# A change to a kernel

A Trainium2 kernel in raw Bass. Each change is traced through the code before it is run; then its result is given, and at the end why.

## The inputs

From the reference program:

~~~python
D_MODEL = 1024
BATCH = 1
SEQ = 1024
DEPTH = 1
DEC_BATCH = 8
DEC_SEQ = 1
PAST_LEN = 8192
PAGE_SIZE = 128
D_MLSTM = D_MODEL // 2
N_HEADS = 4
DK = D_MLSTM // N_HEADS
DV = DK
CHUNK = 128
D_CONV = D_MODEL - D_MLSTM
CONV_W = 31
D_IN = 4 * D_MLSTM + 2 * N_HEADS + 2 * D_CONV
N_GROUPS = 4
EXP_PER_GROUP = 8
N_EXPERTS = N_GROUPS * EXP_PER_GROUP
TOP_K = 2
D_EXPERT = 256
EPS = 1e-6
kernel_name = "hymba_mlstm_conformer_hiermoe_step"
_drawn_inputs = setup_inputs
def setup_inputs(seed: int = 0) -> dict:
    key = jax.random.key(seed)
    ks = jax.random.split(key, 32)
    f32 = jnp.float32
    def nrm(k, shape, scale):
        return jax.random.normal(k, shape, f32) * scale
    return {
        "x_prompt": nrm(ks[0], (BATCH, SEQ, D_MODEL), 1.0),
        "x_sample": nrm(ks[1], (DEC_BATCH, DEC_SEQ, D_MODEL), 1.0),
        "c_prompt": nrm(ks[2], (BATCH, D_MODEL), 1.0),
        "c_sample": nrm(ks[3], (DEC_BATCH, D_MODEL), 1.0),
        "state_mlstm_C": nrm(ks[4], (DEPTH, DEC_BATCH, N_HEADS, DK, DV), 0.1),
        "state_mlstm_n": nrm(ks[5], (DEPTH, DEC_BATCH, N_HEADS, DK), 0.1),
        "state_mlstm_m": nrm(ks[6], (DEPTH, DEC_BATCH, N_HEADS), 1.0),
        "cache_conv": nrm(ks[7], (DEPTH, DEC_BATCH, CONV_W - 1, D_CONV), 0.5),
        "w_ada": nrm(ks[8], (DEPTH, D_MODEL, 6 * D_MODEL), 0.5 * D_MODEL ** -0.5),
        "b_ada": nrm(ks[9], (DEPTH, 6 * D_MODEL), 0.02),
        "norm1_g": 1.0 + nrm(ks[10], (DEPTH, D_MODEL), 0.05),
        "w_in": nrm(ks[11], (DEPTH, D_MODEL, D_IN), D_MODEL ** -0.5),
        "b_igate": nrm(ks[12], (DEPTH, N_HEADS), 0.1),
        "b_fgate": 3.0 + nrm(ks[13], (DEPTH, N_HEADS), 0.5),
        "mh_norm_g": 1.0 + nrm(ks[14], (DEPTH, N_HEADS, DV), 0.05),
        "w_dw": nrm(ks[15], (DEPTH, CONV_W, 1, D_CONV), CONV_W ** -0.5),
        "b_dw": nrm(ks[16], (DEPTH, D_CONV), 0.02),
        "conv_ln_g": 1.0 + nrm(ks[17], (DEPTH, D_CONV), 0.05),
        "conv_ln_b": nrm(ks[18], (DEPTH, D_CONV), 0.02),
        "w_out": nrm(ks[19], (DEPTH, D_MODEL, D_MODEL), D_MODEL ** -0.5),
        "norm2_g": 1.0 + nrm(ks[20], (DEPTH, D_MODEL), 0.05),
        "w_grp_router": nrm(ks[21], (DEPTH, D_MODEL, N_GROUPS), D_MODEL ** -0.5),
        "b_grp_router": nrm(ks[22], (DEPTH, N_GROUPS), 0.01),
        "w_exp_router": nrm(ks[23], (DEPTH, D_MODEL, N_EXPERTS), D_MODEL ** -0.5),
        "b_exp_router": nrm(ks[24], (DEPTH, N_EXPERTS), 0.01),
        "w_gate": nrm(ks[25], (DEPTH, N_EXPERTS, D_MODEL, D_EXPERT), D_MODEL ** -0.5),
        "w_up": nrm(ks[26], (DEPTH, N_EXPERTS, D_MODEL, D_EXPERT), D_MODEL ** -0.5),
        "w_down": nrm(ks[27], (DEPTH, N_EXPERTS, D_EXPERT, D_MODEL), D_EXPERT ** -0.5),
        "final_g": 1.0 + nrm(ks[28], (D_MODEL,), 0.05),
    }
def setup_inputs(seed=0):
    import zlib
    import numpy as np
    out = dict(_drawn_inputs(seed))
    spreads = {}
    factors = {'mh_norm_g': 5.838,
     'b_dw': 6.632,
     'conv_ln_g': 6.049,
     'conv_ln_b': 8.0,
     'norm2_g': 3.067,
     'b_grp_router': 8.0,
     'b_exp_router': 8.0}
    for name, (base, spread) in spreads.items():
        noise = np.random.default_rng([zlib.crc32(name.encode()), seed]).standard_normal(out[name].shape)
        drawn = base * np.exp(spread * noise) if base else spread * noise
        out[name] = __import__('jax').numpy.asarray(drawn.astype(out[name].dtype))
    for name, factor in factors.items():
        out[name] = (out[name] * factor).astype(out[name].dtype)
    return out
~~~

## The kernel

This version passes the check below. Parts that the changes do not touch are left out, as marked.

~~~python
from contextlib import ExitStack
import concourse.bass as bass
from concourse import mybir
F32 = mybir.dt.float32
F32R = mybir.dt.float32r
BF16 = mybir.dt.bfloat16
I32 = mybir.dt.int32
ALU = mybir.AluOpType
ACT = mybir.ActivationFunctionType
AXX = mybir.AxisListType.X
P = 128
D = 1024
KD = D // P
T = 1024
NC_ = T // P
S = 8
NT = NC_ + 1
NTOK = T + S
TW = NTOK // 3
H = 4
DH = 128
# ... lines 22 to 26 left out
DIN = 4 * H * DH + 2 * H + 2 * CB * P
EPS = 1e-6
QK = DH ** -0.5
ACC = (6, 7, 6)
TAPS1 = 11
U0, GB0, Q0, K0, V0, O0 = 0, 4, 8, 12, 16, 20
NZ = 24
VA = DH + 2
NG, EPG, NE, FE = 4, 8, 32, 256
NR = NG + NE
# ... lines 37 to 46 left out
STEPS = {
# ... lines 48 to 50 left out
    "DVE": (
        "modr_zero dve_consts lists_zero c9T_ready u_ready rows_in sB_ready conv_sum centred "
        "conv_scaled snew_ready sh_ready ssq_ready feats_ready mlstm_done stage1_over gmax_ready "
        "ediff_ready mask_ready sidx_ready nov_ready glists_ready experts_go experts_done"),
    "ACT": (
        "csilu softplus_ready srow_ready squares crstd_ready vtok_ready conv_done nnew_ready "
        "srstd_ready gexp_ready eexp_ready g2b_ready"),
# ... lines 58 to 63 left out
        self.eng, self.sem, self.n, self.base = eng, sem, 0, None
# ... lines 65 to 77 left out
def build(nc, x_prompt, x_sample, c_prompt, c_sample, C0, n0, m0, cache, w_ada, b_ada, norm1_g, w_in,
          b_ig, b_fg, mh_g, w_dw, b_dw, cln_g, cln_b, w_out, norm2_g, w_grp, b_grp, w_er, b_er,
          w_gate, w_up, w_down, final_g,
          y_p, y_s, C_p, n_p, m_p, conv_p, C_s, n_s, m_s, conv_s):
# ... lines 82 to 88 left out
    with ExitStack() as ctx:
        sems = {}
        def sem(name):
            if name not in sems:
                sems[name] = ctx.enter_context(nc.semaphore(name))
            return sems[name]
        def step(name):
            return sem("steps_" + STEP[name][0])
        def after(name):
            return STEP[name][1]
        def once(name):
            return step(name), after(name)
# ... lines 101 to 112 left out
        ps = ctx.enter_context(nc.psum_tensor("ps", [P, 8, 512], F32))
# ... lines 114 to 129 left out
        logits = sb(ctx, "logits", [P, NT, NR])
# ... lines 131 to 181 left out
        wr = sb(st1, "wr", [P, KD, NR])
        rbias = sb(st1, "rbias", [P, NR])
        bcv = sb(st1, "bcv", [P, 3, D])
        sm = sb(st1, "sm", [P, 12, S * H])
        ntok = sb(st1, "ntok", [S * H, DH])
        vtok = sb(st1, "vtok", [S, H * DH])
        utail = sb(st1, "utail", [PAD, CB * P])
        usam = sb(st1, "usam", [S, CB * P])
        kw = sb(st1, "kw", [P, H, DH])
# ... lines 191 to 196 left out
        hn = sb(st1, "hn", [P, H, DH])
# ... lines 198 to 210 left out
        h2T = sb(st1, "h2T", [P, KD, P])
# ... lines 212 to 254 left out
        C0_CONV = 4 * H * DH + 2 * H
# ... lines 256 to 258 left out
        def u_at(blk, w, n):
            return z[:, U0 + blk, w:w + n]
# ... lines 261 to 270 left out
        TAILS, MEAN, YB, BB = 4, 6, 6, (6, 0)
        def c0(b, h):
            return z[:, U0 + b // 2, ((b % 2) * H + h) * DH:((b % 2) * H + h + 1) * DH]
        def bcs(i):
            return z[0:S, U0 + i, 0:D]
# ... lines 276 to 305 left out
        def act_rest(act, chain):
# ... lines 307 to 313 left out
            act.activation(z[:, U0:U0 + CB, PAD:ZW], z[:, GB0:GB0 + CB, PAD:ZW], ACT.Square).then_inc(step("squares"), 1)
# ... lines 315 to 327 left out
            def broadcasts(k, out):
                for i in range(3):
                    act.wait_ge(sem("bcv_ps"), 3 * k + i + 1)
                    n = (P, S)[k]
                    act.activation(out(i), ps[0:n, BB[k]:BB[k] + 2, :].rearrange("p b n -> p (b n)"), ACT.Copy)\
                       .then_inc(sem("bcv_ready"), 1)
            def sample_stage(c):
# ... lines 335 to 337 left out
                if c == 2:
                    act.wait_ge(step("nnew_ps"), after("nnew_ps"))
                    act.activation(ntok[:, :], ps[0:S * H, 1, 128:128 + DH], ACT.Copy).then_inc(step("nnew_ready"), 1)
                if c in (2, 3):
                    act.wait_ge(step("qc_ps"), after("qc_ps"))
                    for b in range(4 * c - 8, 4 * c - 4):
                        for h in range(H):
                            act.activation(c0(b, h), c0(b, h), ACT.Copy, scale=sB[:, h, 1, b:b + 1])\
                               .then_inc(sem("c0_scaled"), 1)
                if c == 3:
                    act.wait_ge(step("svar_ps"), after("svar_ps"))
                    chain(act.activation(sm[:, 8, :], ps[:, 0, 384:416], ACT.Ln, bias=epst[:, :], scale=1.0 / DH))
                    act.activation(sm[:, 8, :], sm[:, 8, :], ACT.Exp, scale=-0.5).then_inc(step("srstd_ready"), 1)
                if c == NC_ - 1:
                    act.wait_ge(sem("c_out"), 64)
                    broadcasts(1, bcs)
            def tile_stats(i, n):
                act.wait_ge(sem("x2_ready"), i + 1)
                b = i % 2
                chain(act.activation(h2[0:n, :], x2[0:n, b, :], ACT.Square, accum_out=ssq[0:n, b, 0:1]))
                chain(act.activation(ssq[0:n, b, 1:2], ssq[0:n, b, 0:1], ACT.Ln, bias=epst[0:n, :], scale=1.0 / D))
                act.activation(ssq[0:n, b, 1:2], ssq[0:n, b, 1:2], ACT.Exp, scale=-0.5).then_inc(sem("rs2_ready"), 1)
            def tile_h2T(i, n):
                act.wait_ge(sem("h2T_ps"), i + 1)
                if i:
                    act.wait_ge(sem("lg_ps"), i)
                act.activation(h2T[:, :, 0:n],
                               ps[:, 6:8, :].rearrange("p a (k n) -> p (a k) n", k=4)[:, :, 0:n], ACT.Copy)\
                   .then_inc(sem("h2T_ready"), 1)
            for c in range(NC_):
                act.wait_ge(sem("w_ps"), c + 1)
                if c:
                    act.wait_ge(sem("kw_ready"), c)
                for h in range(H):
                    act.activation(wx[:, h, :], ps[:, 1, h * P:(h + 1) * P], ACT.Exp, bias=rowsT[:, c, 32 + h:33 + h])\
                       .then_inc(sem("wx_ready"), 1)
                act.wait_ge(sem("v_ps"), c + 1)
                if c:
# ... lines 376 to 389 stand in the diff
                    sample_stage(c)
                act.wait_ge(sem("var_ready"), c + 1)
                chain(act.activation(lst[:, 2, :], bag[:, :, 1], ACT.Ln, bias=epst[:, :]))
                act.activation(lst[:, 3, :], lst[:, 2, :], ACT.Exp, scale=-0.5).then_inc(sem("hrstd_ready"), 1)
                if c == 0:
                    conv_swish()
                else:
                    sample_stage(c)
                if c:
                    tile_stats(c - 1, P)
            tile_h2T(NC_ - 2, P)
            tile_stats(NC_ - 1, P)
            tile_h2T(NC_ - 1, P)
            tile_stats(NC_, S)
            tile_h2T(NC_, S)
            moe_act(act, chain)
        def dve_rest(dve, chain):
            def signal(name):
                chain.wait()
                dve.memset(mark(), 0.0).then_inc(step(name) if name in STEP else sem(name), 1)
            dve.wait_ge(step("rowsT_ps"), after("rowsT_ps"))
            for g in range(2):
                chain.last(dve.tensor_copy(rowsT[:, 4 * g:4 * g + 4, :],
                                           ps[:, 6 + g, 0:4 * 72].rearrange("p (c r) -> p c r", c=4)[:, :, 0:68]))
            chain.last(dve.tensor_copy(dec[:, :, :], ps[:, 6, 300:300 + H * NC_].rearrange("p (h c) -> p h c", h=H)))
            chain.last(dve.tensor_copy(sB[:, :, :, :], ps[:, 7, 300:300 + H * 3 * S].rearrange("p (h f b) -> p h f b", h=H, f=3)))
            signal("sB_ready")
            zc = z[:, GB0:GB0 + CB, :]
            dve.wait_ge(step("cT_ps"), after("cT_ps"))
            for g in range(2):
                chain.last(dve.tensor_copy(
                    cT[:, :, 4 * g:4 * g + 4, 0:PAD],
                    ps[:, 2 + g, 0:4 * 4 * PAD].rearrange("p (k b w) -> p k b w", k=CB, b=4)))
            chain(dve.tensor_copy(cT[:, :, :, PAD], z[:, U0:U0 + CB, SC:ZW]))
# ... lines 424 to 445 left out
            chain.last(dve.memset(vaug[:, :, DH:DH + 1], 1.0))
            chain.last(dve.memset(vaug[:, :, DH + 1:VA], 0.0))
# ... lines 448 to 453 left out
            def sample_stage(c):
# ... lines 455 to 457 left out
                    dve.wait_ge(step("n0T_ps"), after("n0T_ps"))
                    n0v = ps[:, 0, 0:S * H].rearrange("p (b h) -> p h b", h=H)
                    chain.last(dve.tensor_tensor(hb(sm[:, 0, :]), q, k, ALU.mult))
                    chain.last(dve.tensor_tensor(hb(sm[:, 1, :]), n0v, q, ALU.mult))
                    chain.last(dve.tensor_copy(hb(sm[:, 2, :]), n0v))
                    chain(dve.scalar_tensor_tensor(out=hb(sm[:, 9, :]), in0=k, scalar=QK, in1=w_, op0=ALU.mult, op1=ALU.mult))
                    chain(dve.tensor_tensor(hb(sm[:, 10, :]), hb(sm[:, 2, :]), ai, ALU.mult))
                    chain(dve.tensor_tensor(sm[:, 11, :].rearrange("p (b h) -> p h b", h=H), hb(sm[:, 10, :]),
                                            hb(sm[:, 9, :]), ALU.add))
                    signal("snew_ready")
                if c == 1:
                    dve.wait_ge(step("qc_ps"), after("qc_ps"))
                    dots = ps[:, 0, 256:320].rearrange("p (f h b) -> p f h b", f=2, h=H)
                    chain.last(dve.scalar_tensor_tensor(out=hb(sm[:, 3, :]), in0=dots[:, 0], scalar=QK, in1=w_,
                                                        op0=ALU.mult, op1=ALU.mult))
                    chain.last(dve.tensor_tensor(hb(sm[:, 4, :]), dots[:, 1], ai, ALU.mult))
                    chain(dve.tensor_tensor(hb(sm[:, 6, :]), ps[:, 1, 64:96].rearrange("p (h b) -> p h b", h=H), ai, ALU.mult))
                    chain.last(dve.tensor_tensor(hb(sm[:, 7, :]), hb(sm[:, 3, :]), v, ALU.mult))
                    chain(dve.tensor_tensor(sm[:, 4, :], sm[:, 4, :], sm[:, 3, :], ALU.add))
                    chain(dve.scalar_tensor_tensor(out=sm[:, 4, :], in0=sm[:, 4, :], scalar=-1.0, in1=sm[:, 4, :],
                                                   op0=ALU.mult, op1=ALU.max))
                    chain(dve.tensor_tensor(hb(sm[:, 4, :]), hb(sm[:, 4, :]), em, ALU.max))
                    chain.last(dve.reciprocal(sm[:, 5, :], sm[:, 4, :]))
                    chain(dve.tensor_tensor(sm[:, 6, :], sm[:, 6, :], sm[:, 7, :], ALU.add))
                    chain(dve.tensor_tensor(sm[:, 6, :], sm[:, 6, :], sm[:, 5, :], ALU.mult))
                    signal("sh_ready")
                if c == 2:
                    dve.wait_ge(step("smean_ps"), after("smean_ps"))
                    chain(dve.scalar_tensor_tensor(out=sm[:, 6, :], in0=ps[:, 0, 320:352], scalar=-1.0 / DH, in1=sm[:, 6, :],
                                                   op0=ALU.mult, op1=ALU.add))
                    chain(dve.tensor_tensor(sm[:, 7, :], sm[:, 6, :], sm[:, 6, :], ALU.mult))
                    signal("ssq_ready")
                if c == 4:
                    dve.wait_ge(step("srstd_ready"), after("srstd_ready"))
# ... lines 492 to 499 stand in the diff
                            dve.scalar_tensor_tensor(out=c0(b, h), in0=ps[:, b % 2, h * DH:(h + 1) * DH],
                                                     scalar=sm[:, 9, h * S + b:h * S + b + 1], in1=c0(b, h),
                                                     op0=ALU.mult, op1=ALU.add).then_inc(sem("cnew_ready"), 1)
            def tile_x2(i, n):
                b = i % 2
                yb, bc_ = (YB, lambda j: bcv[:, j, :]) if i < NC_ else (0, bcs)
                dve.wait_ge(sem("y_ps"), i + 1)
                if i == 0:
                    dve.wait_ge(sem("bcv_ready"), 3)
                elif i == NC_:
                    dve.wait_ge(sem("bcv_ready"), 6)
                if i:
                    dve.wait_ge(sem("h2_out"), 16 * i)
                    dve.wait_ge(sem("h2T_ps"), i)
# ... lines 514 to 519 stand in the diff
                hv = h2[0:n, :].rearrange("t (k p) -> t p k", k=KD)
                chain(dve.scalar_tensor_tensor(out=hv, in0=dp(x2[0:n, b, :]), scalar=ssq[0:n, b, 1:2],
                                               in1=dp(bc_(1)), op0=ALU.mult, op1=ALU.mult))
                dve.tensor_tensor(hv, hv, dp(bc_(2)), ALU.add).then_inc(sem("h2_ready"), 1)
# ... lines 524 to 530 stand in the diff
                dve.wait_ge(sem("wx_ready"), 4 * (c + 1))
                if c:
                    dve.wait_ge(sem("num_ps"), c)
                dve.scalar_tensor_tensor(out=sT[:, :, :], in0=ps[:, 0, :].rearrange("p (h t) -> p h t", h=H), scalar=QK,
                                         in1=wx[:, :, :], op0=ALU.mult, op1=ALU.mult).then_inc(sem("sT_ready"), 1)
                dve.wait_ge(sem("k_ps"), c + 1)
                if c:
                    dve.wait_ge(sem("kv_ps"), c)
# ... lines 539 to 545 stand in the diff
                                  ps[:, 4:6, 0:2 * VA].rearrange("p a (h d) -> p a h d", h=2),
                                  n2s[:, :, :].rearrange("p (a h) d -> p a h d", a=2), ALU.add).then_inc(sem("num_ready"), 1)
                dve.wait_ge(sem("kv_ps"), c + 1)
                for h in range(H):
                    dve.scalar_tensor_tensor(out=caug[:, h, :], in0=caug[:, h, :], scalar=dec[:, h, c:c + 1],
                                             in1=ps[:, 2 + h // 2, (h % 2) * VA:(h % 2) * VA + VA],
                                             op0=ALU.mult, op1=ALU.add).then_inc(sem("caug_ready"), 1)
                dve.wait_ge(sem("num_ready"), c + 1)
                chain(dve.scalar_tensor_tensor(out=lst[:, 0, :], in0=num[:, :, DH], scalar=-1.0, in1=num[:, :, DH],
                                               op0=ALU.mult, op1=ALU.max))
                chain(dve.tensor_tensor(lst[:, 0, :], lst[:, 0, :], rowsT[:, c, 64:64 + H], ALU.max))
                chain(dve.reciprocal(lst[:, 1, :], lst[:, 0, :]))
                if c:
                    dve.wait_ge(sem("hT_ps"), c)
                chain(dve.tensor_tensor(hn[:, :, :], num[:, :, 0:DH],
                                        bc(lst[:, 1, :].rearrange("p (h o) -> p h o", o=1), DH), ALU.mult))
                for h in range(H):
                    chain.last(dve.bn_stats(bst[:, h, :], hn[:, h, :]))
                chain.wait()
                for h in range(H):
                    chain.last(dve.bn_aggr(bag[:, h, :], bst[:, h, :]))
                signal("var_ready")
                chain(dve.tensor_tensor(hn[:, :, :], hn[:, :, :], bc(bag[:, :, 0:1], DH), ALU.subtract))
                dve.wait_ge(sem("hrstd_ready"), c + 1)
                dve.tensor_tensor(hn[:, :, :], hn[:, :, :], bc(lst[:, 3, :].rearrange("p (h o) -> p h o", o=1), DH),
# ... lines 571 to 576 stand in the diff
                    dve.wait_ge(sem("y_ps"), c - 1)
                dve.tensor_tensor(featT[:, c % 2, :, :], ps[:, 4, :].rearrange("p (h t) -> p h t", h=H),
                                  z[:, O0:O0 + H, PAD + c * P:PAD + (c + 1) * P], ALU.mult).then_inc(sem("feat_ready"), 1)
                if c:
# ... lines 581 to 591 stand in the diff
            pe.wait_ge(sem("z_evac"), NZ + 2)
            pe.wait_ge(step("u_ready"), after("u_ready"))
            pe.wait_ge(step("sB_ready"), after("sB_ready"))
            for g in range(2):
                for b in range(CB):
                    mm = pe.transpose(ps[:, 2 + g, b * 4 * PAD:(b + 1) * 4 * PAD], crow[:, g, b * P:(b + 1) * P],
                                      ident[0:4 * PAD, 0:4 * PAD])
            mm.then_inc(step("cT_ps"), 1)
            for b in range(CB):
                pe.transpose(ps[0:PAD, TAILS, b * P:(b + 1) * P], z[:, U0 + b, T:SC], ident[:, :])
                mm = pe.transpose(ps[0:S, TAILS + 1, b * P:(b + 1) * P], z[:, U0 + b, SC:ZW], ident[:, :])
            mm.then_inc(step("tails_ps"), 1)
            def channel_sums(first, name):
                for k in range(3):
                    a, n = (PAD + 512 * k, 512) if k < 2 else (SC, S)
                    out = ps[:, MEAN + k, :] if k < 2 else ps[:, 5, 0:S]
                    for b in range(CB):
                        mm = pe.matmul(out, ones[:, :], z[:, first + b, a:a + n], start=(b == 0), stop=(b == CB - 1))
                mm.then_inc(step(name), 1)
            pe.wait_ge(sem("tails_ready"), 2)
            pe.wait_ge(step("conv_sum"), after("conv_sum"))
            channel_sums(GB0, "mean_ps")
            def broadcasts(k):
                for i, (src, at) in enumerate(((modT, 2 * KD), (A2, 0), (modT, 3 * KD))):
                    if i:
                        pe.wait_ge(sem("bcv_ready"), 3 * k + i)
                    for q in range(KD):
                        if k == 0:
                            out = ps[:, BB[0] + q // 4, (q % 4) * P:(q % 4 + 1) * P]
                            lhs = src[:, at + q, 0:1].broadcast_to([P, P])
                        else:
                            out, lhs = ps[0:S, BB[1] + q // 4, (q % 4) * P:(q % 4 + 1) * P], src[:, at + q, 1:9]
                        mm = pe.matmul(out, lhs, ident[:, :], start=True, stop=True)
                    mm.then_inc(sem("bcv_ps"), 1)
            def sample_stage(c):
                pe.wait_ge(sem("n2_ready"), 4 * (c + 1))
                if c == 0:
                    pe.wait_ge(sem("n0_in"), 16)
                    pe.transpose(ps[:, 0, 0:S * H], ntok[:, :], ident[0:S * H, 0:S * H]).then_inc(step("n0T_ps"), 1)
                    for h in range(H):
                        mm = pe.transpose(ps[0:S, 1, h * DH:(h + 1) * DH], z[:, V0 + h, SC:ZW], ident[:, :])
                    mm.then_inc(step("vtok_ps"), 1)
                if c == 1:
                    pe.matmul(ps[:, 0, 256:320], ones[:, :], sm[:, 0:2, :].rearrange("p f n -> p (f n)"), start=True, stop=True)
                    pe.wait_ge(sem("c0_in"), 64)
                    for b in range(S):
                        for h in range(H):
                            mm = pe.matmul(ps[:, 1, 64 + h * S + b:65 + h * S + b], c0(b, h),
                                           z[:, Q0 + h, SC + b:SC + b + 1], start=True, stop=True)
                    mm.then_inc(step("qc_ps"), 1)
                if c == 2:
                    pe.transpose(ps[0:S * H, 1, 128:128 + DH], sm[:, 11, :], ident[:, :]).then_inc(step("nnew_ps"), 1)
# ... lines 644 to 660 stand in the diff
                if i == 0:
                    pe.wait_ge(sem("wout_in"), 16)
                    pe.wait_ge(step("conv_done"), after("conv_done"))
                if i == NC_:
                    pe.wait_ge(step("feats_ready"), after("feats_ready"))
                    pe.wait_ge(sem("bcv_ready"), 6)
                bank = YB if i < NC_ else 0
                for k in range(KD):
                    if k >= H:
                        lhs = z[:, GB0 + k - H, PAD + i * P:PAD + i * P + n]
                    else:
                        lhs = featT[:, i % 2, k, :] if i < NC_ else featS[:, k, :]
                    for a in range(2):
                        mm = pe.matmul(ps[0:n, bank + a, :], lhs, wout[:, k, a * 512:(a + 1) * 512],
                                       start=(k == 0), stop=(k == KD - 1))
# ... lines 676 to 693 stand in the diff
                tok = slice(PAD + c * P, PAD + (c + 1) * P)
                if c:
                    for reader, count in sample_read[c - 1]:
                        pe.wait_ge(reader, count)
                    pe.wait_ge(sem("n2_ready"), 4 * c)
                    pe.wait_ge(sem("caug_ready"), 1 + H * c)
                for h in range(H):
                    mm = pe.matmul(ps[:, 0, h * P:(h + 1) * P], z[:, K0 + h, tok], z[:, Q0 + h, tok], start=True, stop=True)
                mm.then_inc(sem("s_ps"), 1)
                pe.matmul(ps[:, 1, :], identb[:, :], causal[:, :].rearrange("p (o n) -> p o n", o=1).broadcast_to([P, H, P]),
                          start=True, stop=False, skip_group_check=True)
                for h in range(H):
                    mm = pe.matmul(ps[:, 1, h * P:(h + 1) * P], on_all(h, H), negM[:, c * P:(c + 1) * P], start=False,
                                   stop=(h == H - 1), skip_group_check=True)
                mm.then_inc(sem("w_ps"), 1)
                for h in range(H):
                    mm = pe.transpose(ps[:, 3, h * P:(h + 1) * P], z[:, V0 + h, tok], ident[:, :])
                mm.then_inc(sem("v_ps"), 1)
                for h in range(H):
                    mm = pe.transpose(ps[:, 2, h * P:(h + 1) * P], z[:, K0 + h, tok], ident[:, :])
                mm.then_inc(sem("k_ps"), 1)
# ... lines 715 to 732 stand in the diff
                    mm = pe.matmul(ps[:, 4 + h // 2, (h % 2) * VA:(h % 2) * VA + VA], sT[:, h, :], vaug[:, h, :],
                                   start=True, stop=True)
                mm.then_inc(sem("num_ps"), 1)
                pe.wait_ge(sem("kw_ready"), c + 1)
                for h in range(H):
                    mm = pe.matmul(ps[:, 2 + h // 2, (h % 2) * VA:(h % 2) * VA + VA], kw[:, h, :], vaug[:, h, :],
# ... lines 739 to 748 stand in the diff
                for h in range(H):
                    mm = pe.transpose(ps[:, 4, h * P:(h + 1) * P], hn[:, h, :], ident[:, :])
# ... lines 751 to 757 stand in the diff
            router(NC_ - 1, P)
            h2_transpose(NC_, S)
            router(NC_, S)
            moe_pe(pe)
        PAIRS = NE // 2
        def weights(sp, e, b, free):
            def part(dst, w):
                src = w[bass.ds(e, 1), :, :].rearrange("o (p k) f -> p (o k) f", p=P)
                sp.dma_start(dst, src).then_inc(sem(f"w_in{b}"), 16)
            if free is not None:
                sp.wait_ge(sem("elo_ready"), free)
            part(eraw[:, b, :, 0:FE], w_gate)
            part(eraw[:, b, :, FE:2 * FE], w_up)
            if free is not None:
                sp.wait_ge(sem("dlo_ready"), free)
            part(draw[:, b, :, :], w_down)
        def moe_loads(sp):
            sp.wait_ge(sem("h2_ready"), NT)
            for e in range(2):
                weights(sp, e, e, None)
            sp.wait_ge(step("sidx_ready"), after("sidx_ready"))
            sp.wait_ge(sem("list_done"), 16 * 2 * NT)
            sp.dma_start(lists[:, :], list_dram.rearrange("(p m) o -> p (m o)", p=P)).then_inc(sem("lists_in"), 16)
            with sp.Fori(1, PAIRS) as r:
                for b in range(2):
                    weights(sp, r * 2 + b, b, r * 2 - 1 + b)
            sp.wait_ge(step("nov_ready"), after("nov_ready"))
            n = sp.value_load(nov[0:1, 0:1], min_val=0, max_val=NOV)
            with sp.Fori(0, NOV) as j:
                with sp.If(n > j):
                    e = sp.value_load(ovx[0:1, bass.ds(j, 1)], min_val=0, max_val=NE - 1)
                    weights(sp, e, 0, j + NE)
            sp.wait_ge(sem("ye_out0"), n * 16 + 16 * PAIRS)
            sp.wait_ge(sem("ye_out1"), 16 * PAIRS)
            sp.dma_start(fgb[:, :], final_g.rearrange("(o n) -> o n", o=1).broadcast_to([P, D])).then_inc(sem("fg_in"), 16)
# ... lines 793 to 806 left out
            for s, v in (("out_done", 16 * 4), ("m_out", 32), ("c_out", 64), ("state_out", 32), ("x2_out1", 16 * 4),
# ... lines 808 to 961 left out
        def moe_dve(dve, chain):
# ... lines 963 to 974 left out
            lg, le = logits[:, :, 0:NG], logits[:, :, NG:NR]
# ... lines 976 to 1192 left out
        def _(sp):
            def load(dst, src, s):
                sp.dma_start(dst, src).then_inc(sem(s), 16)
            load(c9[0:1, :], c_prompt, "c_in")
            load(c9[1:9, :], c_sample, "c_in")
            for at, n, v in ((0, MB, b_ada), (MB, KD, norm1_g), (MB + KD, KD, norm2_g), (MB + 2 * KD, H, mh_g),
                             (MB + 2 * KD + 4, CB, b_dw), (MB + 2 * KD + 8, CB, cln_g),
                             (MB + 2 * KD + 12, CB, cln_b)):
                load(vecs[at:at + n, :], v if len(v.shape) == 2 else v.rearrange("(b p) -> b p", p=P), "vec_in")
            load(wdw[:, :], w_dw, "vec_in")
            load(bi[:, :], b_ig.rearrange("(h o) -> h o", o=1), "gbias_in")
            load(bf[:, :], b_fg.rearrange("(h o) -> h o", o=1), "gbias_in")
            def ada_load(n):
# ... lines 1206 to 1208 left out
                load(wada[:, k, :], w_ada[k * P:(k + 1) * P, g * AG:(g + 1) * AG], f"wada_in{k}")
            for t in range(NT):
                if t >= 2:
                    sp.wait_ge(sem("xn_done"), t - 1)
                load(xt[0:rows[t], t % 2, :], x_d[t], f"x_in{t % 2}")
                if 1 <= t:
                    ada_load(t - 1)
                if t == NT - 2:
                    load(wraw[:, 0, :, :], w_in_v[:, :, C0_CONV:C0_CONV + 256], "wraw_in0")
            for u in range(1, 2):
                load(wraw[:, u, :, :], w_in_v[:, :, C0_CONV + 256 * u:C0_CONV + 256 * (u + 1)], f"wraw_in{u}")
            load(wgt[:, :, :], w_in_v[:, :, 4 * H * DH:4 * H * DH + 2 * H], "wgt_in")
            load(m0t[:, :], m0.rearrange("b h -> h b"), "m0_in")
            def w_in_load(m, u, col):
                sp.wait_ge(sem("z_done"), m * 4 + 2 * u)
                sp.dma_start(wraw[:, u, :, :], w_in_v[:, :, bass.ds(m * 512 + (col + 256 * u), 256)])\
                  .then_inc(sem(f"wraw_in{u}"), 16)
            for n in range(KD, 2 * KD):
                ada_load(n)
            for u in range(2):
                w_in_load(1, u, C0_CONV)
            for n in range(2 * KD, 3 * KD):
                ada_load(n)
            w_in_load(CROUNDS, 0, -512 * CROUNDS)
            w_in_load(CROUNDS, 1, -512 * CROUNDS)
            w_in_load(CROUNDS + 1, 0, -512 * CROUNDS)
            w_in_load(CROUNDS + 1, 1, -512 * CROUNDS)
            sp.wait_ge(step("rows_in"), after("rows_in"))
            load(m_p.rearrange("(h o) -> h o", o=1), mrow[:, T - 1:T], "m_out")
            load(m_s.rearrange("b h -> h b"), mrow[:, T:NTOK], "m_out")
            with sp.Fori(CROUNDS + 2, SPLITS) as m:
                for u in range(2):
                    w_in_load(m, u, -512 * CROUNDS)
            sp.wait_ge(sem("z_done"), NZ + 2)
            load(crow[:, :, :], cache.rearrange("(g b) w c -> (b w) g c", g=2), "crow_in")
            load(wout[:, :, :], w_out.rearrange("(k p) n -> p k n", p=P), "wout_in")
            load(wr[:, :, 0:NG], w_grp.rearrange("(p k) n -> p k n", p=P), "wr_in")
            load(wr[:, :, NG:NR], w_er.rearrange("(p k) n -> p k n", p=P), "wr_in")
            load(rbias[:, 0:NG], b_grp.rearrange("(o n) -> o n", o=1).broadcast_to([P, NG]), "wr_in")
            load(rbias[:, NG:NR], b_er.rearrange("(o n) -> o n", o=1).broadcast_to([P, NE]), "wr_in")
            load(conv_s[:, 0:PAD - 1, :], cache[:, 1:PAD, :], "out_done")
            load(ntok[:, :], n0.rearrange("b h d -> (b h) d"), "n0_in")
            sp.wait_ge(sem("tails_ready"), 2)
            load(conv_p, utail[:, :], "out_done")
            load(conv_s[:, PAD - 1, :], usam[:, :], "out_done")
            sp.wait_ge(step("sumsq_ps"), after("sumsq_ps"))
            for i in range(4):
                load(z[:, U0 + i, 0:8 * DH].rearrange("p (x e) -> p x e", x=8),
                     C0[2 * i:2 * i + 2].rearrange("b h d e -> d (b h) e"), "c0_in")
            sp.wait_ge(step("conv_scaled"), after("conv_scaled"))
            for t in range(NT):
                b = t % 2
                if t >= 2:
                    sp.wait_ge(sem(f"x2_out{b}"), 16 * (t // 2))
                    sp.wait_ge(sem("h2_ready"), t - 1)
                load(x2[0:rows[t], b, :], x_d[t], f"xr_in{b}")
                if t >= 1:
                    store_tile(sp, t - 1)
# ... lines 1267 to 1273 stand in the diff
                             z[:, U0 + i, 0:8 * DH].rearrange("p (x e) -> p x e", x=8), "c_out")
            store_tile(sp, NT - 1)
            sp.wait_ge(step("mlstm_done"), after("mlstm_done"))
            load(C_p.rearrange("h d e -> d h e"), caug[:, :, 0:DH], "state_out")
            load(n_p.rearrange("h d -> d h"), caug[:, :, DH], "state_out")
            moe_loads(sp)
        @block.gpsimd
        def _(pool):
            chain = Chain(pool, sem("pool_chain"))
            pool.memset(ident[:, :], 0.0).then_inc(sem("pool_chain"), 1)
            pool.memset(identb[:, :], 0.0).then_inc(sem("pool_chain"), 1)
            pool.memset(causal[:, :], 0.0).then_inc(sem("pool_chain"), 1)
            pool.memset(ones[:, :], 1.0).then_inc(sem("pool_chain"), 1)
            chain.n = 4
            chain.wait()
            for m in (ident, identb):
                pool.affine_select(out=m[:, :], in_=m[:, :], compare_op=ALU.not_equal, fill=1.0, base=0,
                                   pattern=[[-1, P]], channel_multiplier=1).then_inc(sem("consts"), 1)
            pool.affine_select(out=causal[:, :], in_=causal[:, :], compare_op=ALU.is_ge, fill=-BIG, base=0,
                               pattern=[[1, P]], channel_multiplier=-1).then_inc(sem("consts"), 1)
            pool.affine_select(out=ustrict[:, :], in_=ones[:, :], compare_op=ALU.is_gt, fill=0.0, base=0,
                               pattern=[[1, P]], channel_multiplier=-1).then_inc(sem("consts"), 1)
            pool.iota(tokid[:, :, :], pattern=[[1, 2], [2 * P, NT]], base=0, channel_multiplier=2).then_inc(sem("consts"), 1)
            def lo(j, u, v):
                pool.wait_ge(sem("whi_ready"), j + 1)
                block = slice(v * P, (v + 1) * P)
                pool.tensor_tensor(wlo[:, u, :, block], wraw[:, u, :, block], whi[:, v, :, :].bitcast(F32), ALU.subtract)\
                    .then_inc(sem("wlo_ready"), 1)
            lo(0, 0, 0)
            for k in range(1, KD, 2):
                pool.wait_ge(sem("hhi_done"), k + 1)
                pool.tensor_tensor(hlo[:, k, :], hf[:, k, :], hhi[:, k, :].bitcast(F32), ALU.subtract)\
                    .then_inc(sem("hlo_odd"), 1)
            def lo_rounds(first, end):
                with pool.Fori(first, end) as m:
                    for q in range(1, 5):
                        lo(m * 4 + q, (q // 2) % 2, q % 2)
            lo_rounds(0, GROUND - 1)
            pool.wait_ge(sem("ada_used"), NAG * KD)
# ... lines 1313 to 1416 left out
        def _(dve):
# ... lines 1418 to 1474 left out
            chain.last(dve.memset(z[:, U0:U0 + CB, 0:PAD], 0.0))
            dve.wait_ge(sem("sig_gb"), CB)
            chain(dve.tensor_tensor(z[:, U0:U0 + CB, PAD:ZW], z[:, U0:U0 + CB, PAD:ZW], z[:, GB0:GB0 + CB, PAD:ZW], ALU.mult))
# ... lines 1478 to 1481 left out
            def taps(first, end):
                chain.wait()
                with dve.Fori(first, end) as w:
                    for b in range(CB):
                        dve.wait_ge(sem("conv_taps"), w * CB + (b + 1 - CB))
                        dve.scalar_tensor_tensor(
                            out=z[:, GB0 + b, PAD:SC], in0=z[:, U0 + b, bass.ds(w, T)], scalar=wdT[:, b, bass.ds(w, 1)],
# ... lines 1489 to 1589 left out
_OUTS = [(1, T, D), (S, 1, D), (1, 1, H, DH, DH), (1, 1, H, DH), (1, 1, H), (1, 1, PAD, CB * P),
         (1, S, H, DH, DH), (1, S, H, DH), (1, S, H), (1, S, PAD, CB * P)]
_NO_DEPTH = {"x_prompt", "x_sample", "c_prompt", "c_sample", "final_g"}
def kernel(**inputs):
# ... lines 1594 to 1598 left out
    for name in _INS:
# ... lines 1600 to 1604 left out
        elif name not in _NO_DEPTH:
# ... lines 1606 to 1614 left out
~~~

## The check

Each version is built for the chip and then run in the instruction-level simulator with its race detector on. The run must end, and the outputs must be finite and agree with the reference within bounds. A version can fail by a data race, a semaphore race, a deadlock, NaN or inf, wrong values, a read of memory that it has not written, or a refusal by the build. The simulator fills memory that was never written with NaN and refuses most reads of bytes that still belong to an earlier tile.

## Change 1, to the kernel above

~~~diff
--- before.py
+++ after.py
@@ -376,14 +376,14 @@
                     act.wait_ge(sem("kv_ps"), c)
                 act.activation(vaug[:, :, 0:DH], ps[:, 3, :].rearrange("p (h d) -> p h d", h=H), ACT.Copy)\
                    .then_inc(sem("vaug_ready"), 1)
-                if c >= 2:
-                    tile_h2T(c - 2, P)
                 act.wait_ge(sem("n2_ps"), c + 1)
                 if c:
                     act.wait_ge(sem("num_ready"), c)
                 for h in range(H):
                     act.activation(n2s[:, h, :], ps[:, h // 2, (h % 2) * VA:(h % 2) * VA + VA], ACT.Copy,
                                    scale=rowsT[:, c, h:h + 1]).then_inc(sem("n2_ready"), 1)
+                if c >= 2:
+                    tile_h2T(c - 2, P)
                 if c == 0:
                     conv_rstd()
                     broadcasts(0, lambda i: bcv[:, i, :])
@@ -492,8 +492,8 @@
                     chain(dve.tensor_tensor(sm[:, 6, :], sm[:, 6, :], sm[:, 8, :], ALU.mult))
                     chain(dve.tensor_tensor(featS[:, :, :], hb(sm[:, 6, :]), z[:, O0:O0 + H, SC:ZW], ALU.mult))
                     signal("feats_ready")
-                if c in (4, 5):
-                    for b in range(4 * c - 16, 4 * c - 12):
+                if c in (3, 4, 5, 6):
+                    for b in (2 * c - 6, 2 * c - 5):
                         dve.wait_ge(sem("c0_scaled"), H * (b + 1))
                         dve.wait_ge(sem("vB_ps"), b + 1)
                         for h in range(H):
@@ -514,6 +514,9 @@
                 chain(dve.tensor_tensor(h2[0:n, :], ps[0:n, yb:yb + 2, :].rearrange("p b n -> p (b n)"), bc_(0), ALU.mult))
                 dve.wait_ge(sem(f"xr_in{b}"), 16 * (i // 2 + 1))
                 dve.tensor_tensor(x2[0:n, b, :], x2[0:n, b, :], h2[0:n, :], ALU.add).then_inc(sem("x2_ready"), 1)
+            def tile_h2(i, n):
+                b = i % 2
+                bc_ = (lambda j: bcv[:, j, :]) if i < NC_ else bcs
                 dve.wait_ge(sem("rs2_ready"), i + 1)
                 def dp(ap):
                     return ap.rearrange("t (p k) -> t p k", k=KD)
@@ -524,7 +527,7 @@
             def tile_logits(i, n):
                 dve.wait_ge(sem("lg_ps"), i + 1)
                 dve.wait_ge(sem("wr_in"), 64)
-                dve.tensor_tensor(logits[0:n, i, :], ps[0:n, 6, 0:NR], rbias[0:n, :], ALU.add).then_inc(sem("logit_ready"), 1)
+                dve.tensor_tensor(logits[0:n, i, :], ps[0:n, 5, 0:NR], rbias[0:n, :], ALU.add).then_inc(sem("logit_ready"), 1)
             chain(dve.memset(logits[:, :, :], 0.0))
             for c in range(NC_):
                 dve.wait_ge(sem("s_ps"), c + 1)
@@ -539,7 +542,7 @@
                 dve.scalar_tensor_tensor(out=kw[:, :, :], in0=ps[:, 2, :].rearrange("p (h t) -> p h t", h=H), scalar=QK,
                                          in1=bc(wx[:, :, P - 1:P], DH), op0=ALU.mult, op1=ALU.mult).then_inc(sem("kw_ready"), 1)
                 if c >= 2:
-                    tile_logits(c - 2, P)
+                    tile_h2(c - 2, P)
                 dve.wait_ge(sem("num_ps"), c + 1)
                 dve.wait_ge(sem("n2_ready"), 4 * (c + 1))
                 dve.tensor_tensor(num[:, :, :].rearrange("p (a h) d -> p a h d", a=2),
@@ -571,6 +574,8 @@
                                   ALU.mult).then_inc(sem("hn_ready"), 1)
                 if c == 0:
                     conv_scale()
+                if c >= 2:
+                    tile_logits(c - 2, P)
                 sample_stage(c)
                 dve.wait_ge(sem("hT_ps"), c + 1)
                 if c >= 2:
@@ -581,11 +586,12 @@
                     tile_x2(c - 1, P)
             dve.wait_ge(sem("caug_ready"), 1 + H * NC_)
             dve.memset(mark(), 0.0).then_inc(step("mlstm_done"), 1)
+            tile_h2(NC_ - 2, P)
             tile_logits(NC_ - 2, P)
-            tile_x2(NC_ - 1, P)
-            tile_logits(NC_ - 1, P)
-            tile_x2(NC_, S)
-            tile_logits(NC_, S)
+            for i, n in ((NC_ - 1, P), (NC_, S)):
+                tile_x2(i, n)
+                tile_h2(i, n)
+                tile_logits(i, n)
             moe_dve(dve, chain)
         def pe_rest(pe):
             pe.wait_ge(sem("crow_in"), 16)
@@ -644,17 +650,18 @@
                     pe.matmul(ps[:, 0, 320:352], ones[:, :], sm[:, 6, :], start=True, stop=True).then_inc(step("smean_ps"), 1)
                 if c == 3:
                     pe.matmul(ps[:, 0, 384:416], ones[:, :], sm[:, 7, :], start=True, stop=True).then_inc(step("svar_ps"), 1)
-                if c in (4, 5):
-                    for b in range(4 * c - 16, 4 * c - 12):
-                        if b >= 2:
-                            pe.wait_ge(sem("cnew_ready"), H * (b - 1))
+                if c in (3, 4, 5, 6):
+                    for b in (2 * c - 6, 2 * c - 5):
+                        if c == 3:
+                            pe.wait_ge(step("srstd_ready"), after("srstd_ready"))
                         pe.matmul(ps[:, b % 2, :], on_all(b, S), vtok[:, :], start=True, stop=True)\
                           .then_inc(sem("vB_ps"), 1)
                 if c == NC_ - 1:
                     broadcasts(1)
             sample_read = {0: (once("vtok_ready"), once("snew_ready")), 1: (once("sh_ready"),),
-                           2: (once("nnew_ready"), once("ssq_ready")), 3: (once("srstd_ready"),),
-                           4: ((sem("cnew_ready"), 4 * H),), 5: ((sem("cnew_ready"), 8 * H),), 6: ()}
+                           2: (once("nnew_ready"), once("ssq_ready")), 3: ((sem("cnew_ready"), 2 * H),),
+                           4: ((sem("cnew_ready"), 4 * H),), 5: ((sem("cnew_ready"), 6 * H),),
+                           6: ((sem("cnew_ready"), 8 * H),)}
             def out_proj(i, n):
                 if i < NC_:
                     pe.wait_ge(sem("feat_ready"), i + 1)
@@ -676,18 +683,20 @@
                 mm.then_inc(sem("y_ps"), 1)
             def h2_transpose(i, n):
                 pe.wait_ge(sem("h2_ready"), i + 1)
-                if i:
-                    pe.wait_ge(sem("logit_ready"), i)
                 for k in range(KD):
                     mm = pe.transpose(ps[:, 6 + k // 4, (k % 4) * P:(k % 4) * P + n], h2[0:n, k * P:(k + 1) * P],
                                       ident[0:n, 0:n])
                 mm.then_inc(sem("h2T_ps"), 1)
             def router(i, n):
                 pe.wait_ge(sem("h2T_ready"), i + 1)
+                if i + 2 < NC_:
+                    pe.wait_ge(sem("num_ready"), i + 3)
+                elif i:
+                    pe.wait_ge(sem("logit_ready"), i)
                 if i == 0:
                     pe.wait_ge(sem("wr_in"), 64)
                 for k in range(KD):
-                    mm = pe.matmul(ps[0:n, 6, 0:NR], h2T[:, k, 0:n], wr[:, k, :], start=(k == 0), stop=(k == KD - 1))
+                    mm = pe.matmul(ps[0:n, 5, 0:NR], h2T[:, k, 0:n], wr[:, k, :], start=(k == 0), stop=(k == KD - 1))
                 mm.then_inc(sem("lg_ps"), 1)
             pe.wait_ge(sem("caug_ready"), 1)
             for c in range(NC_):
@@ -715,18 +724,16 @@
                 if c == 0:
                     pe.wait_ge(step("squares"), after("squares"))
                     channel_sums(U0, "sumsq_ps")
-                if c >= 2:
-                    h2_transpose(c - 2, P)
                 pe.wait_ge(sem("sT_ready"), c + 1)
                 for h in range(H):
                     mm = pe.matmul(ps[:, h // 2, (h % 2) * VA:(h % 2) * VA + VA], z[:, Q0 + h, tok], caug[:, h, :],
                                    start=True, stop=True)
                 mm.then_inc(sem("n2_ps"), 1)
-                if c >= 2:
-                    router(c - 2, P)
                 pe.wait_ge(sem("vaug_ready"), c + 1)
                 if c:
                     pe.wait_ge(sem("feat_ready"), c)
+                    if c >= 3:
+                        pe.wait_ge(sem("logit_ready"), c - 2)
                 else:
                     pe.wait_ge(step("crstd_ready"), after("crstd_ready"))
                 for h in range(H):
@@ -739,10 +746,14 @@
                                    start=True, stop=True)
                 mm.then_inc(sem("kv_ps"), 1)
                 if c >= 2:
-                    pe.wait_ge(sem("logit_ready"), c - 1)
+                    h2_transpose(c - 2, P)
                 if c == 0:
                     broadcasts(0)
                 sample_stage(c)
+                if c >= 2:
+                    router(c - 2, P)
+                elif c:
+                    pe.wait_ge(sem("bcv_ready"), 3)
                 if c:
                     out_proj(c - 1, P)
                 pe.wait_ge(sem("hn_ready"), c + 1)
@@ -751,7 +762,6 @@
                 mm.then_inc(sem("hT_ps"), 1)
             h2_transpose(NC_ - 2, P)
             router(NC_ - 2, P)
-            pe.wait_ge(sem("logit_ready"), NC_ - 1)
             out_proj(NC_ - 1, P)
             out_proj(NC_, S)
             h2_transpose(NC_ - 1, P)
@@ -1267,7 +1277,7 @@
                 if t == 3:
                     sp.wait_ge(step("nnew_ready"), after("nnew_ready"))
                     load(n_s.rearrange("b h d -> (b h) d"), ntok[:, :], "out_done")
-                if t == 6:
+                if t == 7:
                     sp.wait_ge(sem("cnew_ready"), S * H)
                     for i in range(4):
                         load(C_s[2 * i:2 * i + 2].rearrange("b h d e -> d (b h) e"),
~~~

### Trace

1. The hunks in order:
 - ACT loop: `tile_h2T(c - 2, P)` moves behind the `n2s` copies (banks 6, 7; `h2T`).
 - DVE `sample_stage`: the cnew work goes from c in (4, 5), four b each, to c in (3, 4, 5, 6), two b each (banks 0, 1; `c0`).
 - `tile_x2` is split; `tile_h2` takes the `rs2_ready` wait and the `h2_ready` increment.
 - Logits are read from bank 5, not 6.
 - DVE loop: `tile_h2(c - 2)` sits before `num`, `tile_logits(c - 2)` after `hn`; the tail is re-sequenced.
 - PE `sample_stage`: vB at c = 3..6, with an `srstd_ready` wait; `sample_read` is changed.
 - PE: `h2_transpose` drops its logit wait; `router` gains `num_ready`/`logit_ready` waits and writes bank 5.
 - PE loop: `h2_transpose` after kv, `router` after `sample_stage`, new `logit_ready` and `bcv_ready` waits; one tail wait is removed.
 - SP: the `C_s` store moves from t == 6 to t == 7.

2. ACT move. At c = 2, does `tile_h2T(0)` wait on something that needs ACT later? It needs `h2T_ps` 1, from `h2_transpose(0)`, after kv at c = 2. Kv needs `vaug_ready` 3 and `kw_ready` 3. ACT gave vaug earlier in the trip, and DVE gives kw from wx and k. `h2_transpose(0)` needs `h2_ready` 1, from `tile_h2(0)`, which needs `rs2_ready` 1, from `tile_stats(0)` at the end of ACT's c = 1. No cycle here.

3. vB and cnew. At c = 3 PE runs b = 0 (bank 0) and b = 1 (bank 1). Are those banks still being read? `n2_ready` 16 covers ACT's `n2s` reads. The `ACT.Ln` read of bank 0 columns 384:416 precedes the Exp that raises `srstd_ready`, with a chain between, and PE waits for it. At c = 4, b = 2, 3 follow `cnew_ready` 8 from `sample_read[3]`; at c = 5, 16; at c = 6, 24; at c = 7, 32. The removed `H * (b - 1)` wait is therefore covered. DVE's `c0_scaled` counts: b = 0, 1 need 4 and 8, reached by ACT at c = 2; b = 7 needs 32, reached at c = 3. ACT at c = 3 scales b = 4..7 while DVE writes b = 0, 1, which lie in other `c0` slices. `srstd_ready` at c = 3 needs `var_ready` 4, which DVE signals ahead of `tile_logits(1)`, so PE's wait is met.

4. Banks 6 and 7. `out_proj(c - 1)` overwrites what ACT reads as h2T; `router(c - 2)` just before it waits `h2T_ready` c - 1. `h2_transpose(c - 2)` overwrites y of tile c - 2; `h2_ready` c - 1 follows `tile_x2(c - 2)` on DVE, with the x2 value passing through ACT's statistics. At c = 1 the added `bcv_ready` 3 protects the broadcasts. Ordered.

5. Bank 5. `router(i)` for i = 0..5 waits `num_ready` i + 3, which at c = i + 2 is c + 1: DVE has finished reading num from banks 4 and 5. The next num matmul at c = 3 waits `logit_ready` 1, at c = 7, `logit_ready` 5. For i = 6, 7, 8 the branch waits `logit_ready` i. The tail logits follow in that sequence. `wr` and `rbias` keep their 64 waits.

6. h2 and x2 buffers. `tile_x2(c - 1)` writes h2 as scratch after `h2_out` 16(c - 1) and `h2T_ps` c - 1, both of tile c - 2. ACT's Square writes h2 after `x2_ready`; DVE rewrites it after `rs2_ready`. The split keeps those edges.

7. SP and `C_s`. Old: issued at t == 6. New, at t == 7, the program order is: wait `x2_out1` 48 and `h2_ready` 6; load tile 7; `store_tile(sp, 6)`; then wait `cnew_ready` 32; then four `c_out` stores. `cnew_ready` 32 comes from DVE at c = 6, so that wait alone is fine. Does anything wait for `c_out` before `store_tile(6)` can go?

8. ACT at c = 7: `if c == NC_ - 1: act.wait_ge(sem("c_out"), 64)` and then `broadcasts(1, bcs)`, since `bcs` overwrites the `c0` slices. ACT therefore raises `bcv_ready` past 3 only after the `C_s` store.

9. PE at c = 7: `sample_stage(7)` calls `broadcasts(1)`, where i = 1 does `pe.wait_ge(sem("bcv_ready"), 3 * k + i)`, that is 4. PE stops there until ACT passes `c_out` 64. Behind it stand `router(5)` and `out_proj(6)`, so `lg_ps` 6 and `y_ps` 7 are not reached.

10. DVE at c = 7: after `hn` it runs `tile_logits(5)`, which waits `lg_ps` 6. That is stuck behind step 9. `tile_x2(6)` would come later and also waits `y_ps` 7. So `x2_ready` 7 is not reached. `tile_h2(6)` follows the loop and waits `rs2_ready` 7, which ACT raises in `tile_stats(6)`, after `sample_stage(7)`. So `h2_ready` 7 is not reached either.

11. What `store_tile(6)` waits for is in lines left out. Tile 6's x2 is complete only at `x2_ready` 7 and its h2 only at `h2_ready` 7. A store of either must wait for its own tile's value, and step 10 shows both sitting behind ACT's `c_out` wait. Whichever it stores, SP is held ahead of the `C_s` loads. The queue is in program order, so the `c_out` DMAs are never issued.

12. Was the old position free of this? At t == 6 `store_tile(5)` comes first, needing tile 5, made by `tile_x2(5)` at c = 6, before any k = 1 broadcast. The old placement had no loop; moving one tile later makes it. The cycle is ACT (`c_out` 64) -> SP (`store_tile(6)`) -> DVE (tile 6) -> PE (`out_proj(6)` behind `bcv_ready` 4) -> ACT. The Trainium skill's page on debugging hangs names an unsatisfiable set of semaphore waits as a usual cause of a hang.

13. Weighing. The bank moves and buffer waits close in steps 3 to 6. The cycle depends on program order alone, so it should occur on every schedule at c = 7. The one hidden link is the wait inside `store_tile`, which its data forces. The forecast is a deadlock: the simulator should stop with ACT waiting on `c_out`, PE on `bcv_ready` 4, DVE on `lg_ps` 6 and SP in the store of tile 6.

Verdict before the run: it deadlocks (chance of passing: 5 in 100).

### Result

The version deadlocked.

~~~text
DeadlockException: Deadlock detected!
simulate(): machine quiescent with 41 timeline(s) still parked — deadlock:
  core 0 I-1387: parked on SemWait { wait: SyncWait { sync_type: semaphore, id: 139, ant_name: Some("c_out"), wait_mode: sem_ge_imm, wait_value: Some(64), wait_reg: None }, receive_overhead_ns: 4 }
  core 0 I-229: parked on SemWait { wait: SyncWait { sync_type: semaphore, id: 132, ant_name: Some("x2_ready"), wait_mode: sem_ge_imm, wait_value: Some(7), wait_reg: None }, receive_overhead_ns: 0 }
  core 0 I-2488: parked on SemWait { wait: SyncWait { sync_type: semaphore, id: 202, ant_name: Some("lg_ps"), wait_mode: sem_ge_imm, wait_value: Some(6), wait_reg: None }, receive_overhead_ns: 11 }
  core 0 I-507: parked on SemWait { wait: SyncWait { sync_type: semaphore, id: 120, ant_name: Some("steps_DVE"), wait_mode: sem_ge_imm, wait_value: Some(16), wait_reg: None }, receive_overhead_ns: 35 }
  core 0 I-5633: parked on SemWait { wait: SyncWait { sync_type: semaphore, id: 192, ant_name: Some("bcv_ready"), wait_mode: sem_ge_imm, wait_value: Some(4), wait_reg: None }, receive_overhead_ns: 29 }
[cut]
~~~

## Trying a fix

Steps 7 to 12 found this fault. The message shows waits for `c_out` 64, `bcv_ready` 4, `lg_ps` 6 and `x2_ready` 7, the last likely inside `store_tile(6)`. The `C_s` stores must be issued before that tile's wait, so `t == 7` returns to `t == 6`.

~~~diff
--- before.py
+++ after.py
@@ -1278,5 +1278,5 @@
                     sp.wait_ge(step("nnew_ready"), after("nnew_ready"))
                     load(n_s.rearrange("b h d -> (b h) d"), ntok[:, :], "out_done")
-                if t == 7:
+                if t == 6:
                     sp.wait_ge(sem("cnew_ready"), S * H)
                     for i in range(4):
~~~

`store_tile(5)` needs at most `h2_ready` 6, which `tile_h2(5)` gives at c = 7 before `num`, ahead of the `k = 1` broadcasts. `cnew_ready` 32 comes at c = 6, so all four `c_out` stores can be issued and ACT can pass. The remaining risk lies in what the deadlock hid: the tail, and left-out expert code that may reuse bank 5, where the last logits now sit. The printed waits close, so a pass is likely. Chance of passing: 85 in 100.

The patched version passed the check.

The pass confirms that the loop is gone, and that bank 5 and the tail hid no second fault from the check; it was not run on a chip. The patch cures the fault and gives up only the move to `t == 7`. That `store_tile(5)` needs at most `h2_ready` 6 was a guess at left-out lines. The top of `t == 7`, ahead of the tile's loads and store, is another place by the printed order.

## Why change 1 failed

The deciding rule is each queue's printed program order: a DMA behind a blocked wait on SP is never issued, so its completion count cannot rise. In the kernel before the change, `store_tile(5)` stood ahead of the `C_s` stores, and `tile_x2(5, P)` ends at c = 6, before ACT waits for those stores. A chip would hang too, by that program order.

The trace in hindsight. The forecast was right, by the right cause. Steps 8 to 11 decided it by following the waits back to SP, and they hold. Step 11 rested on the left-out body of `store_tile`; the parked wait for tile 6's x2 fits it, though the message does not name the queue. Step 12's inference about the old position is borne out: the patched version returns the store to `t == 6` and passed in the simulator, with the bank and buffer changes of steps 3 to 6 still in it. Its `store_tile(5)` now has the later `tile_h2(5)` ahead of it, at c = 7, but still before PE's `broadcasts(1)`. The trace named no second fault, and none showed.

To carry over. When a DMA issue moves later on an in-order queue, list every wait now ahead of it and follow each to its producer, then on through the waits that stand ahead of that producer on its own queue, checking that no such chain, however many queues it crosses, reaches a wait that only that DMA's own completion can satisfy.
